# A change to a kernel

A Trainium2 kernel in Tile for eight cores. Each change is traced through the code before it is run; then its result is given, and at the end why.

## The inputs

From the reference program:

~~~python
D_MODEL = 2048
BATCH = 1
SEQ = 256
DEPTH = 1
PLE_DIM = 256
ATTN_HEADS = 8
ATTN_HEAD_DIM = 128
ATTN_BLOCK = 128
MLSTM_HEADS = 4
MLSTM_QK_DIM = 128
MLSTM_V_DIM = 256
MLSTM_CHUNK = 64
CONV_WIDTH = 4
ATTN_WIDTH = ATTN_HEADS * ATTN_HEAD_DIM
MLSTM_QK_WIDTH = MLSTM_HEADS * MLSTM_QK_DIM
MLSTM_WIDTH = MLSTM_HEADS * MLSTM_V_DIM
MIX_WIDTH = ATTN_WIDTH + MLSTM_WIDTH
D_FF = -(-8 * D_MODEL // (3 * 256)) * 256
IN_WIDTHS = (ATTN_WIDTH, ATTN_WIDTH, ATTN_WIDTH, ATTN_HEADS,
             MLSTM_QK_WIDTH, MLSTM_QK_WIDTH, MLSTM_WIDTH, MLSTM_HEADS, MLSTM_HEADS, MLSTM_WIDTH)
IN_COLS = sum(IN_WIDTHS)
EPS = 1e-6
kernel_name = 'fox_mlstm_parallel_hybrid_block'
_first_inputs = setup_float32
_narrow_inputs = setup_float32
~~~

The reference program's inputs, by name, type and shape, before any split over the cores:

~~~text
x: bfloat16 [1, 256, 2048]
p: bfloat16 [1, 1, 256, 256]
w_norm_mix: bfloat16 [1, 2048]
w_in: bfloat16 [1, 2048, 6160]
fox_f_bias: bfloat16 [1, 8]
q_norm_w: bfloat16 [1, 128]
k_norm_w: bfloat16 [1, 128]
mlstm_conv_w: bfloat16 [1, 4, 1024]
mlstm_conv_b: bfloat16 [1, 1024]
mlstm_i_bias: bfloat16 [1, 4]
mlstm_f_bias: bfloat16 [1, 4]
mlstm_out_norm_w: bfloat16 [1, 1024]
w_out: bfloat16 [1, 2048, 2048]
w_norm_ffn: bfloat16 [1, 2048]
w_ffn_gate: bfloat16 [1, 2048, 5632]
w_ffn_up: bfloat16 [1, 2048, 5632]
w_ffn_down: bfloat16 [1, 5632, 2048]
w_norm_ple: bfloat16 [1, 2048]
w_ple_gate: bfloat16 [1, 2048, 2048]
w_ple_proj: bfloat16 [1, 256, 2048]
w_ple_post_norm: bfloat16 [1, 2048]
~~~

## The kernel

This version passes the check below.

~~~python
import concourse.bass as bass
from concourse import mybir
from concourse.replica_groups import get_hbm_peer
BF = mybir.dt.bfloat16
F32 = mybir.dt.float32
ALU = mybir.AluOpType
ACTF = mybir.ActivationFunctionType
AX = mybir.AxisListType
GROUPS = [list(range(8))]
EPS = 1e-6
QS = 128 ** -0.5
BIG = 1e30
D = 2048
NFF = 704
def input_shard_spec():
    c = ("core_a", "core_b", "hbm")
    q = ("hbm", "core_a", "core_b")
    pair = ("core_a", "core_b")
    return {
        "x": (None, None, "hbm"),
        "w_norm_mix": (None, "hbm"),
        "w_in": (None, "hbm", None),
        "fox_f_bias": (None, c),
        "mlstm_i_bias": (None, pair),
        "mlstm_f_bias": (None, pair),
        "mlstm_out_norm_w": (None, c),
        "w_out": (None, None, q),
        "w_norm_ffn": (None, q),
        "w_ffn_gate": (None, None, c),
        "w_ffn_up": (None, None, c),
        "w_ffn_down": (None, c, None),
        "w_norm_ple": (None, q),
        "w_ple_gate": (None, None, q),
        "w_ple_proj": (None, None, q),
        "w_ple_post_norm": (None, q),
    }
class InOrder:
    def __init__(self, tc, eng):
        self.tc, self.eng, self.last = tc, eng, None
    def __getattr__(self, name):
        fn = getattr(self.eng, name)
        def call(*a, **k):
            one = fn(*a, **k)
            ins = getattr(one, "ins", None)
            if ins is not None:
                if self.last is not None:
                    self.tc.add_manual_dep(ins, self.last, mybir.DependencyInfo(mybir.DependencyClass.NoSync,
                                                                                mybir.DependencyReason.DATA))
                self.last = ins.name
            return one
        return call
def kernel(tc, ins, outs):
    nc = tc.nc
    out = outs[0][0]
    V, A, PE, GP, SP = nc.vector, nc.scalar, nc.tensor, nc.gpsimd, nc.sync
    with tc.sbuf_pool(name="sb", bufs=1) as sb, tc.sbuf_pool(name="wk", bufs=2) as wk, tc.sbuf_pool(name="ov", bufs=1) as ov, \
            tc.psum_pool(name="ps", bufs=6) as ps, tc.psum_pool(name="pt", bufs=2) as pt:
        def T(name, shape, dt=F32):
            return sb.tile(shape, dt, name=name)
        def O(name, kb, shape, dt=F32):
            return ov.tile(shape, dt, name=name, offset=int(kb * 1024))
        def P(name, shape=(128, 512), dt=F32):
            return ps.tile(list(shape), dt, name=name, tag="acc")
        def PT(name, shape, dt=BF):
            return pt.tile(list(shape), dt, name=name, tag="tp")
        mm = PE.matmul
        tsl = [slice(0, 128), slice(128, 256)]
        rvg = T("rvg", [128, 8])
        rvq = [T(f"rvq{t}", [128, 2, 1, 128]) for t in range(2)]
        rvm = [T(f"rvm{t}", [128, 2, 128]) for t in range(2)]
        rvv = [T(f"rvv{t}", [128, 2, 1, 128]) for t in range(2)]
        rvo = [T(f"rvo{t}", [128, 1, 128]) for t in range(2)]
        m1 = [T(f"m1{h}", [128, 258], BF) for h in range(2)]
        e1 = [T(f"e1{h}", [128, 8, 258], BF) for h in range(2)]
        m2 = [T(f"m2{h}", [128, 260], BF) for h in range(2)]
        e2 = [T(f"e2{h}", [128, 8, 260], BF) for h in range(2)]
        m3 = [T(f"m3{h}", [128, 8, 256], BF) for h in range(2)]
        e3 = [T(f"e3{h}", [128, 8, 256], BF) for h in range(2)]
        m4 = [T(f"m4{h}", [128, 258], BF) for h in range(2)]
        m5 = [T(f"m5{h}", [128, 256], BF) for h in range(2)]
        shared = [rvg[:]] + [r[:] for r in rvq + rvm + rvv + rvo + e1 + e2 + e3]
        with tc.collective(replica_groups=GROUPS, shared_outs=shared, sems=19) as cc:
            body(tc, ins, out, T, O, P, PT, wk, cc, rvg, rvq, rvm, rvv, rvo, m1, e1, m2, e2, m3, e3, m4, m5)
def body(tc, ins, out, T, O, P, PT, wk, cc, rvg, rvq, rvm, rvv, rvo, m1, e1, m2, e2, m3, e3, m4, m5):
    nc = tc.nc
    GP, SP = nc.gpsimd, nc.sync
    V, A, PE = (InOrder(tc, e) for e in (nc.vector, nc.scalar, nc.tensor))
    mm = PE.matmul
    tsl = [slice(0, 128), slice(128, 256)]
    def swap(i, dst, src):
        for arm in tc.SwitchCoreId([mybir.EngineType.Pool]):
            pr = get_hbm_peer(arm.pa)
            cc.remote_dma(dst, src, remote_sem=cc.sems[i], pid=pr.peer_pid, routing_id=pr.peer_routing_id,
                          dma_engine_mask=pr.peer_dma_mask)
        cc.wait_inc(cc.sems[i], 16, acquire=[dst], expected_ns=1500)
    hist = []
    NOSYNC = mybir.DependencyInfo(mybir.DependencyClass.NoSync, mybir.DependencyReason.DATA)
    SYNC = mybir.DependencyInfo(mybir.DependencyClass.Sync, mybir.DependencyReason.DATA)
    def bulk(dst, src, after=None, depth=3):
        one = SP.dma_start(out=dst, in_=src)
        if hist:
            tc.add_manual_dep(one.ins, hist[-1], NOSYNC)
        if len(hist) >= depth:
            tc.add_manual_dep(one.ins, hist[-depth], SYNC)
        if after is not None:
            tc.add_manual_dep(one.ins, after, SYNC)
        hist.append(one.ins.name)
    xsrc = ins["x"][0].rearrange("(t p) d -> p t d", p=128)
    x = O("x", 24, [128, 2, 1024], BF)
    prm = T("prm", [8, 128], BF)
    bias = T("bias", [128, 3], BF)
    prm2 = T("prm2", [13, 128], BF)
    A.dma_start(out=prm[:], in_=ins["w_norm_mix"][0].rearrange("(k p) -> k p", p=128))
    for t in range(2):
        SP.dma_start(out=x[:, t, :], in_=xsrc[:, t, :])
    pid = SP.partition_id()
    j2 = pid // 2
    bA = (nc.scalar.partition_id() + 1) % 2
    pidV = nc.vector.partition_id()
    bV, jV = pidV % 2, pidV // 2
    nc.scalar.preload_act_table_set("natural_log_exp_and_others")
    wsrc = ins["w_in"][0].rearrange("(k p) c -> p k c", p=128)
    wb = {}
    woff = {"aq": 0, "ak": 4, "mq": 8, "mk": 10, "mv": 12, "av": 16, "mo": 20}
    wg = T("wg", [128, 8, 4], BF)
    for nm, off, n in (("aq", j2 * 256, 256), ("ak", j2 * 256 + 1024, 256), ("mq", j2 * 128 + 3080, 128),
                       ("mk", j2 * 128 + 3592, 128), ("mv", j2 * 256 + 4104, 256), ("av", j2 * 256 + 2048, 256),
                       ("mo", j2 * 256 + 5136, 256)):
        wb[nm] = O("w_" + nm, woff[nm], [128, 8, n], BF)
        bulk(wb[nm][:], wsrc[:, :, bass.ds(off, n)])
        if nm == "aq":
            for i, goff in enumerate((pid + 3072, j2 + 5132, j2 + 5128, j2 * 2 + (pid + 1) % 2 + 3072)):
                SP.dma_start(out=wg[:, :, i:i + 1], in_=wsrc[:, :, bass.ds(goff, 1)])
    pin = T("pin", [128, 2, 256], BF)
    bulk(pin[:], ins["p"][0, 0].rearrange("(t p) d -> p t d", p=128))
    wpp = T("wpp", [128, 2, 256], BF)
    bulk(wpp[:], ins["w_ple_proj"][0].rearrange("(k p) c -> p k c", p=128))
    wo = T("wo", [128, 16, 256], BF)
    wosrc = ins["w_out"][0].rearrange("(k p) c -> p k c", p=128)
    for i in range(2):
        bulk(wo[:, 8 * i:8 * i + 8, :], wosrc[:, 8 * i:8 * i + 8, :])
    rows = T("rows", [128, 3, 256], BF)
    for i, nm in enumerate(("w_norm_ffn", "w_norm_ple", "w_ple_post_norm")):
        bulk(rows[:, i, :], ins[nm][0:1, :].partition_broadcast(128))
    gsrc = ins["w_ffn_gate"][0].rearrange("(k p) c -> p k c", p=128)
    usrc = ins["w_ffn_up"][0].rearrange("(k p) c -> p k c", p=128)
    wgu = []
    for c0, n in ((0, 256), (256, 256), (512, 192)):
        wgu.append(T(f"wgu{len(wgu)}", [128, 16, 2, n], BF))
    def load_gu(i, k, **how):
        c0, n = ((0, 256), (256, 256), (512, 192))[i]
        bulk(wgu[i][:, k:k + 8, 0, :], gsrc[:, k:k + 8, c0:c0 + n], **how)
        bulk(wgu[i][:, k:k + 8, 1, :], usrc[:, k:k + 8, c0:c0 + n])
    load_gu(0, 0)
    ident = T("ident", [128, 128])
    GP.memset(ident[:], 1.0)
    GP.affine_select(ident[:], ident[:], pattern=[[-1, 128]], compare_op=ALU.is_equal, fill=0.0, base=0,
                     channel_multiplier=1)
    identb = T("identb", [128, 128], BF)
    V.tensor_copy(identb[:], ident[:])
    ones = T("ones", [128, 128])
    V.memset(ones[:], 1.0)
    onesb = T("onesb", [128, 128], BF)
    V.memset(onesb[:], 1.0 / 128)
    onecb = T("onecb", [128, 1], BF)
    V.memset(onecb[:], 1.0)
    zrow = T("zrow", [128, 128])
    V.memset(zrow[:], 0.0)
    nhalf = T("nhalf", [128, 8])
    V.memset(nhalf[:], -0.5)
    pidG = GP.partition_id()
    hdG = (pidG // 2) * 128
    GP.dma_start(out=bias[:, 0:1], in_=ins["fox_f_bias"][0:1, 0:1].partition_broadcast(128))
    GP.dma_start(out=bias[:, 1:2], in_=ins["mlstm_f_bias"][0:1, 0:1].partition_broadcast(128))
    GP.dma_start(out=bias[:, 2:3], in_=ins["mlstm_i_bias"][0:1, 0:1].partition_broadcast(128))
    uext = T("uext", [128, 256])
    nuext = T("nuext", [128, 256])
    GP.memset(uext[:], 1.0)
    GP.affine_select(uext[:, 0:128], uext[:, 0:128], pattern=[[1, 128]], compare_op=ALU.is_ge, fill=0.0, base=0,
                     channel_multiplier=-1)
    for s_ in range(2):
        GP.dma_start(out=prm2[3 + 4 * s_:7 + 4 * s_, :], in_=ins["mlstm_conv_w"][0][:, bass.ds(hdG + 512 * s_, 128)])
        GP.dma_start(out=prm2[11 + s_:12 + s_, :], in_=ins["mlstm_conv_b"][0:1, bass.ds(hdG + 512 * s_, 128)])
    GP.dma_start(out=prm2[0:1, :], in_=ins["q_norm_w"][0:1, :])
    GP.dma_start(out=prm2[1:2, :], in_=ins["k_norm_w"][0:1, :])
    GP.dma_start(out=prm2[2:3, :], in_=ins["mlstm_out_norm_w"][0:1, :])
    maskp = T("maskp", [128, 128])
    GP.memset(maskp[:], 0.0)
    GP.affine_select(maskp[:], maskp[:], pattern=[[1, 128]], compare_op=ALU.is_ge, fill=BIG, base=0,
                     channel_multiplier=-1)
    maskb = T("maskb", [128, 128], BF)
    GP.memset(maskb[:], 0.0)
    GP.affine_select(maskb[:], maskb[:], pattern=[[-1, 128]], compare_op=ALU.is_ge, fill=-BIG, base=0,
                     channel_multiplier=1)
    up = T("up", [128, 2, 259], BF)
    GP.memset(up[:], 0.0)
    wu = P("wu")
    for i in range(28):
        mm(wu[:, 0:128], identb[:], identb[:], start=True, stop=True)
    prp = PT("prp", [128, 33])
    PE.transpose(prp[:, 0:8], prm[0:8, :], identb[0:8, 0:8])
    wcol = T("wcol", [128, 8])
    V.tensor_copy(wcol[:], prp[:, 0:8])
    ssx = T("ssx", [128, 2])
    V.scalar_tensor_tensor(m3[0][:, 0:4, :].rearrange("p a b -> p (a b)"), x[:, 0, :], 1.0, x[:, 0, :], ALU.mult, ALU.mult, accum_out=ssx[:, 0:1])
    xhi = O("xhi", 28, [128, 8, 256], BF)
    xlo = O("xlo", 32, [128, 8, 256], BF)
    for i in range(2):
        tp = PT("xt", [128, 4, 256])
        for t in range(2):
            for k in range(4):
                kk = 4 * i + k
                PE.transpose(tp[:, k, tsl[t]], x[:, t, kk * 128:(kk + 1) * 128], identb[:])
        for k in range(4):
            kk = 4 * i + k
            A.activation(xhi[:, kk, :], tp[:, k, :], ACTF.Copy, scale=wcol[:, kk:kk + 1])
        for k in range(4):
            kk = 4 * i + k
            V.scalar_tensor_tensor(xlo[:, kk, :], tp[:, k, :], wcol[:, kk:kk + 1], xhi[:, kk, :], ALU.mult,
                                   ALU.subtract)
    A.activation(m3[1][:, 0:4, :].rearrange("p a b -> p (a b)"), x[:, 1, :], ACTF.Square, accum_out=ssx[:, 1:2])
    V.tensor_scalar(nuext[:], uext[:], -1.0, None, op0=ALU.mult)
    sg = T("sg", [128, 2, 4])
    gpd = {}
    def proj_gates():
        gp = P("gp")
        for xx in (xhi, xlo):
            for t in range(2):
                for k in range(8):
                    mm(gp[:, 4 * t:4 * t + 4], xx[:, k, tsl[t]], wg[:, k, :], start=(t == 0 and xx is xhi and k == 0),
                       stop=(t == 1 and xx is xlo and k == 7))
        gpv = gpd[0] = gp[:, 0:8].rearrange("p (t c) -> p t c", t=2)
        V.tensor_copy(sg[:, :, 0:1], gpv[:, :, 3:4])
        V.tensor_copy(sg[:, :, 1:3], gpv[:, :, 1:3])
        V.tensor_copy(sg[:, :, 3:4], ssx[:].rearrange("p (t c) -> p t c", c=1))
        swap(0, rvg[:], sg[:].rearrange("p t c -> p (t c)"))
    psq, psm, psv, pso = {}, {}, {}, {}
    def proj_qk(t, i):
        nm = ("aq", "ak")[i]
        if i == 0:
            psq[t] = P("p_qk", [128, 2, 2, 128])
        p_ = psq[t]
        for xx in (xhi, xlo):
            for h in range(2):
                for k in range(8):
                    mm(p_[:, i, h, :], wb[nm][:, k, h * 128:(h + 1) * 128], xx[:, k, tsl[t]],
                       start=(i == 0 and h == 0 and xx is xhi and k == 0), stop=(i == 1 and h == 1 and xx is xlo and k == 7))
        if i == 1:
            s_ = wk.tile([128, 2, 1, 128], F32, name="sq_")
            A.copy(s_[:], p_[:, :, bass.ds(bA, 1), :])
            swap(1 + 4 * t, rvq[t][:], s_[:])
    def proj_mqk(t):
        p_ = psm[t] = P("p_mqk", [128, 2, 128])
        for i, nm in enumerate(("mq", "mk")):
            for k in range(8):
                mm(p_[:, i, :], wb[nm][:, k, :], xhi[:, k, tsl[t]], start=(k == 0), stop=(k == 7))
        s_ = wk.tile([128, 2, 128], F32, name="sm_")
        A.copy(s_[:], p_[:])
        swap(2 + 4 * t, rvm[t][:], s_[:])
    def proj_v(t):
        p_ = psv[t] = P("p_v", [128, 2, 2, 128])
        for i, nm in enumerate(("mv", "av")):
            for k in range(8):
                mm(p_[:, i, :, :].rearrange("p h c -> p (h c)"), xhi[:, k, tsl[t]], wb[nm][:, k, :], start=(k == 0), stop=(k == 7))
        s_ = wk.tile([128, 2, 1, 128], F32, name="sv_")
        A.copy(s_[:], p_[:, :, bass.ds(bA, 1), :])
        swap(3 + 4 * t, rvv[t][:], s_[:])
    def proj_o(t):
        p_ = pso[t] = P("p_o", [128, 2, 128])
        for h in range(2):
            for k in range(8):
                mm(p_[:, h, :], wb["mo"][:, k, h * 128:(h + 1) * 128], xhi[:, k, tsl[t]], start=(k == 0), stop=(k == 7))
        s_ = wk.tile([128, 1, 128], F32, name="so_")
        A.copy(s_[:], p_[:, bass.ds(bA, 1), :])
        swap(4 + 4 * t, rvo[t][:], s_[:])
    pc = T("pc", [128, 13])
    wqs = T("wqs", [128, 1])
    hcb = T("hcb", [128, 2])
    dg = T("dg", [128, 8, 128], BF)
    def params():
        prp2 = PT("prp2", [128, 33])
        PE.transpose(prp2[:, 0:13], prm2[:], identb[0:13, 0:13])
        V.tensor_copy(pc[:], prp2[:, 0:13])
        V.tensor_scalar(wqs[:], pc[:, 0:1], QS, None, op0=ALU.mult)
        V.tensor_scalar(hcb[:], pc[:, 11:13], -1.0, None, op0=ALU.mult)
        for j in range(8):
            V.tensor_scalar(dg[:, j, :], identb[:], pc[:, 3 + j:4 + j], None, op0=ALU.mult)
    msx = T("msx", [128, 2])
    emsx = T("emsx", [128, 2])
    rstd = T("rstd", [128, 2])
    gt = T("gt", [128, 2, 3])
    lf = T("lf", [128, 2, 2])
    dgr = T("dgr", [128, 2, 128])
    dge = T("dge", [128, 2, 128])
    def gates():
        rv = rvg[:].rearrange("p (t c) -> p t c", t=2)
        V.tensor_tensor(msx[:].rearrange("p (t c) -> p t c", c=1), ssx[:].rearrange("p (t c) -> p t c", c=1), rv[:, :, 3:4], ALU.add)
        V.tensor_scalar(msx[:], msx[:], 1.0 / D, EPS, op0=ALU.mult, op1=ALU.add)
        lnx = T("lnx", [128, 2])
        A.activation(lnx[:], msx[:], ACTF.Ln)
        A.activation(rstd[:], lnx[:], ACTF.Exp, scale=-0.5)
        gs_ = T("gsum", [128, 2, 3])
        V.tensor_tensor(gs_[:], gpd[0][:, :, 0:3], rv[:, :, 0:3], ALU.add)
        V.tensor_scalar(emsx[:], msx[:], EPS, None, op0=ALU.mult)
        for t in range(2):
            V.scalar_tensor_tensor(gt[:, t, :], gs_[:, t, :], rstd[:, t:t + 1], bias[:], ALU.mult, ALU.add)
        gab = T("gab", [128, 2, 2])
        A.activation(gab[:], gt[:, :, 0:2], ACTF.Abs)
        gex = T("gex", [128, 2, 2])
        A.activation(gex[:], gab[:], ACTF.Exp, scale=-1.0)
        gln = T("gln", [128, 2, 2])
        A.activation(gln[:], gex[:], ACTF.Ln, bias=1.0)
        for t in range(2):
            V.tensor_scalar(dgr[:, t, :], ident[:], rstd[:, t:t + 1], None, op0=ALU.mult)
            V.tensor_scalar(dge[:, t, :], ident[:], emsx[:, t:t + 1], None, op0=ALU.mult)
        V.scalar_tensor_tensor(lf[:], gt[:, :, 0:2], 0.0, gln[:], ALU.min, ALU.subtract)
    def bc(ap):
        return ap.to_broadcast([128, 128])
    rrow = T("rrow", [128, 256])
    acol = T("acol", [128, 2])
    mrow = T("mrow", [128, 256])
    enm = T("enm", [128, 256])
    wt = [T("wt0", [128, 1, 128]), T("wt1", [128, 2, 128])]
    def rowscale():
        rrp = P("rrp")
        for t in range(2):
            mm(rrp[:, tsl[t]], ones[:], dgr[:, t, :], start=True, stop=True)
        V.tensor_copy(rrow[:], rrp[:, 0:256])
    def mgates(t):
        ap_ = P("arp")
        f_ = lambda s: bc(lf[:, s, 1:2])
        a, fr = ap_[:, 0:128], ap_[:, 128:256]
        if t == 0:
            mm(a, f_(0), nuext[:, 0:128], start=True, stop=False)
            mm(a, bc(gt[:, 0, 2:3]), ident[:], start=False, stop=True)
            mm(fr, f_(0), uext[:, 0:128], start=True, stop=True)
            mm(ap_[:, 256:257], uext[:, 0:128], lf[:, 0, 1:2], start=True, stop=True)
        else:
            mm(a, f_(0), nuext[:, 128:256], start=True, stop=False)
            mm(a, f_(1), nuext[:, 0:128], start=False, stop=False)
            mm(a, bc(gt[:, 1, 2:3]), ident[:], start=False, stop=True)
            mm(fr, f_(0), uext[:, 128:256], start=True, stop=False)
            mm(fr, f_(1), uext[:, 0:128], start=False, stop=True)
            mm(ap_[:, 256:257], ones[:], lf[:, 0, 1:2], start=True, stop=False)
            mm(ap_[:, 256:257], uext[:, 0:128], lf[:, 1, 1:2], start=False, stop=True)
        V.tensor_tensor(acol[:, t:t + 1], gt[:, t, 2:3], ap_[:, 256:257], ALU.subtract)
        mr = mrow[:, tsl[t]]
        V.tensor_tensor_scan(mr, a, zrow[:], 0.0 if t == 0 else mrow[:, 127:128], ALU.max, ALU.max)
        V.tensor_tensor(enm[:, tsl[t]], fr, mr, ALU.add)
        A.activation(enm[:, tsl[t]], enm[:, tsl[t]], ACTF.Exp, scale=-1.0)
        if t == 1:
            A.activation(wt[1][:, 0, :], mr, ACTF.Exp, scale=-1.0, bias=acol[:, 0:1])
        V.tensor_tensor(wt[t][:, t, :], mr, maskp[:], ALU.add)
        A.activation(wt[t][:, t, :], wt[t][:, t, :], ACTF.Exp, scale=-1.0, bias=acol[:, t:t + 1])
    def put_stat(m, c, s_):
        V.tensor_copy(m[:, c:c + 1], s_)
        V.tensor_tensor(m[:, c + 1:c + 2], s_, m[:, c:c + 1], ALU.subtract)
    qk = T("qk", [128, 2, 256])
    def qk_norm(t):
        qr = wk.tile([128, 2, 128], F32, name="qr")
        V.tensor_tensor(qr[:].rearrange("p i (o c) -> p i o c", o=1), psq[t][:, :, bass.ds(bV, 1), :], rvq[t][:], ALU.add)
        sq = wk.tile([128, 2, 128], BF, name="sq")
        A.activation(sq[:], qr[:], ACTF.Square)
        qp = P("qp", [128, 2, 128])
        for i in range(2):
            mm(qp[:, i, :], ones[:], dge[:, t, :], start=True, stop=False)
            mm(qp[:, i, :], onesb[:], sq[:, i, :], start=False, stop=True)
        rq = wk.tile([128, 2, 128], F32, name="rq")
        A.activation(rq[:], qp[:], ACTF.Ln)
        A.activation(rq[:], rq[:], ACTF.Exp, scale=-0.5)
        for i in range(2):
            V.scalar_tensor_tensor(qk[:, i, tsl[t]], qr[:, i, :], wqs[:] if i == 0 else pc[:, 1:2], rq[:, i, :],
                                   ALU.mult, ALU.mult)
    vm = T("vm", [128, 2, 128])
    va = T("va", [128, 2, 128], BF)
    def v_sum(t):
        vs = wk.tile([128, 2, 128], F32, name="vs")
        V.tensor_tensor(vs[:].rearrange("p i (o c) -> p i o c", o=1), psv[t][:, :, bass.ds(bV, 1), :], rvv[t][:], ALU.add)
        A.activation(vm[:, t, :], vs[:, 0, :], ACTF.Copy, scale=rstd[:, t:t + 1])
        A.activation(va[:, t, :], vs[:, 1, :], ACTF.Copy, scale=rstd[:, t:t + 1])
    atn = {}
    def attn_logits(t):
        n = 128 * (t + 1)
        lp = P("lp")
        mm(lp[:, 0:n], bc(lf[:, 0, 0:1]), nuext[:, 0:n], start=True, stop=False)
        if t == 1:
            mm(lp[:, 128:256], bc(lf[:, 1, 0:1]), nuext[:, 0:128], start=False, stop=False)
        mm(lp[:, t * 128:n], identb[:], maskb[:], start=False, stop=False)
        mm(lp[:, 0:n], qk[:, 0, tsl[t]], qk[:, 1, 0:n], start=False, stop=True)
        nmx = wk.tile([128, 1], F32, name="nmx")
        V.tensor_reduce(nmx[:], lp[:, 0:n], axis=AX.X, op=ALU.max, negate=True)
        pr = wk.tile([128, 256], F32, name="pr")
        rs = wk.tile([128, 1], F32, name="rs")
        A.activation(pr[:, 0:n], lp[:, 0:n], ACTF.Exp, bias=nmx[:], accum_out=rs[:])
        V.reciprocal(rs[:], rs[:])
        pb = wk.tile([128, 256], BF, name="pb")
        V.tensor_scalar(pb[:, 0:n], pr[:, 0:n], rs[:], None, op0=ALU.mult)
        atn[t] = pb
    def attn_pt(t):
        pb = atn[t]
        ptt = PT("ptt", [128, 2, 128])
        for s in range(t + 1):
            PE.transpose(ptt[:, s, :], pb[:, s * 128:(s + 1) * 128], identb[:])
        pbt = wk.tile([128, 2, 128], BF, name="pbt")
        V.tensor_copy(pbt[:, 0:t + 1, :], ptt[:, 0:t + 1, :])
        atn[t] = pbt
    def attn_pv(t):
        pbt = atn[t]
        op = P("op")
        for s in range(t + 1):
            mm(op[:, 0:128], va[:, s, :], pbt[:, s, :], start=(s == 0), stop=(s == t))
        A.copy(m1[t][:, 0:128], op[:, 0:128])
    mqk = T("mqk", [128, 2, 256], BF)
    st = [T("st0", [128, 1, 128]), T("st1", [128, 2, 128])]
    hm = T("hm", [128, 256])
    def conv(t):
        us = wk.tile([128, 2, 128], F32, name="us")
        V.tensor_tensor(us[:], psm[t][:], rvm[t][:], ALU.add)
        V.tensor_tensor(up[:, :, 3 + 128 * t:131 + 128 * t], us[:], rrow[:, tsl[t]].rearrange("p (o c) -> p o c", o=1).to_broadcast([128, 2, 128]), ALU.mult)
        zp = P("zp", [128, 2, 128])
        for i in range(2):
            for j in range(4):
                mm(zp[:, i, :], dg[:, 4 * i + j, :], up[:, i, j + 128 * t:j + 128 * t + 128], start=(j == 0), stop=(j == 3))
        th = wk.tile([128, 2, 128], F32, name="th")
        for i in range(2):
            A.activation(th[:, i, :], zp[:, i, :], ACTF.Exp, scale=-1.0, bias=hcb[:, i:i + 1])
        V.tensor_scalar(th[:], th[:], 1e18, None, op0=ALU.min)
        A.activation(th[:], th[:], ACTF.Ln, bias=1.0)
        A.activation(th[:], th[:], ACTF.Exp, scale=-1.0)
        for i in range(2):
            V.scalar_tensor_tensor(mqk[:, i, tsl[t]], zp[:, i, :], pc[:, 11 + i:12 + i], th[:, i, :], ALU.add, ALU.mult)
    def scores(t):
        sp = P("sp", [128, 2, 128])
        for s in range(t + 1):
            mm(sp[:, s, :], mqk[:, 1, tsl[s]], mqk[:, 0, tsl[t]], start=True, stop=True)
        V.scalar_tensor_tensor(st[t][:], sp[:, 0:t + 1, :], QS, wt[t][:], ALU.mult, ALU.mult)
    def numden(t):
        nd = P("nd", [128, 2, 128])
        for s in range(t + 1):
            mm(nd[:, 0, :], ones[:], st[t][:, s, :], start=(s == 0), stop=(s == t))
        for s in range(t + 1):
            mm(nd[:, 1, :], vm[:, s, :], st[t][:, s, :], start=(s == 0), stop=(s == t))
        hden = wk.tile([128, 128], F32, name="hden")
        V.tensor_tensor(hden[:], nd[:, 0, :], enm[:, tsl[t]], ALU.max)
        V.scalar_tensor_tensor(hden[:], nd[:, 0, :], -1.0, hden[:], ALU.mult, ALU.max)
        V.reciprocal(hden[:], hden[:])
        V.tensor_tensor(hm[:, tsl[t]], nd[:, 1, :], hden[:], ALU.mult)
        hsq = wk.tile([128, 128], BF, name="hsq")
        A.activation(hsq[:], hm[:, tsl[t]], ACTF.Square)
        return hsq
    def ogate(t):
        mog = wk.tile([128, 128], F32, name="mog")
        V.tensor_tensor(mog[:].rearrange("p (o c) -> p o c", o=1), pso[t][:, bass.ds(bV, 1), :], rvo[t][:], ALU.add)
        V.tensor_tensor(mog[:], mog[:], rrow[:, tsl[t]], ALU.mult)
        A.activation(mog[:], mog[:], ACTF.Exp, scale=-1.0)
        V.tensor_scalar(mog[:], mog[:], 1e18, None, op0=ALU.min)
        A.activation(mog[:], mog[:], ACTF.Ln, bias=1.0)
        A.activation(mog[:], mog[:], ACTF.Exp, scale=-1.0)
        return mog
    def mout(t, hsq, mog):
        ssp = P("ssp")
        mm(ssp[:, 0:1], hsq[:], onecb[:], start=True, stop=True)
        V.scalar_tensor_tensor(m1[t][:, 128:256], hm[:, tsl[t]], pc[:, 2:3], mog[:], ALU.mult, ALU.mult)
        put_stat(m1[t], 256, ssp[:, 0:1])
    er = T("er", [128, 2, 256])
    xs = T("xs", [128, 2, 256], BF)
    def ebranch():
        V.tensor_copy(xs[:], x[:, :, bass.ds(jV * 256, 256)])
        ptp = PT("ptp", [128, 2, 256])
        for t in range(2):
            for k in range(2):
                PE.transpose(ptp[:, k, tsl[t]], pin[:, t, k * 128:(k + 1) * 128], identb[:])
        pT = T("pT", [128, 2, 256], BF)
        A.copy(pT[:], ptp[:])
        for t in range(2):
            ep = P("ep")
            for k in range(2):
                mm(ep[:, 0:256], pT[:, k, tsl[t]], wpp[:, k, :], start=(k == 0), stop=(k == 1))
            A.copy(er[:, t, :], ep[:, 0:256])
            junk2 = wk.tile([128, 256], F32, name="junk2", tag="junk")
            ess = wk.tile([128, 1], F32, name="ess")
            A.activation(junk2[:], er[:, t, :], ACTF.Square, accum_out=ess[:])
            put_stat(m2[t], 258, ess[:])
    def bcast(i, dst, src):
        cc.remote_dma_broadcast_einops(dst, src[:], remote_sem=cc.sems[9 + i], repeat="R p f -> S p R f")
        cc.wait_inc(cc.sems[9 + i], 16, acquire=[dst])
    def a2a(i, dst, src):
        n_ = cc.remote_dma_broadcast_einops(dst[:], src[:], remote_sem=cc.sems[9 + i], rearrange="R p S f -> S p R f")
        cc.wait_inc(cc.sems[9 + i], n_, acquire=[dst[:]])
    def kslot(e, k):
        kb = k // 2
        return e[:, (kb % 4) * 2 + kb // 4, (k % 2) * 128:(k % 2) * 128 + 128]
    def qblk(r):
        return (r % 2) * 4 + r // 2
    def stat(name, ap, cnt, n_, act_=False):
        r = T(name, [128, n_])
        V.tensor_scalar(r[:], ap, 1.0 / cnt, EPS, op0=ALU.mult, op1=ALU.add)
        if act_:
            A.activation(r[:], r[:], ACTF.Ln)
            A.activation(r[:], r[:], ACTF.Exp, scale=-0.5)
        else:
            GP.tensor_tensor(r[:], r[:], nhalf[:, 0:n_], ALU.pow)
        return r
    x2 = T("x2", [128, 2, 256])
    ew = T("ew", [128, 2, 256])
    rb = T("rb", [128, 2, 128])
    def half_out(h):
        e = e1[h]
        mst = wk.tile([128, 4], F32, name="mst")
        one = nc.vector.tensor_reduce(mst[:], e[:, :, 256:258].rearrange("p (j t) x -> p j t x", t=2), axis=AX.XY, op=ALU.add)
        tc.add_manual_dep(one.ins, V.last, NOSYNC)
        V.last = one.ins.name
        rm = stat(f"rm{h}", mst[:], 256, 4, h == 0)
        pa = P("pa")
        for r in range(8):
            mm(pa[:, 0:256], e[:, r, 0:128], wo[:, r, :], start=(r == 0), stop=(r == 7))
        V.tensor_tensor(x2[:, h, :], pa[:, 0:256], xs[:, h, :], ALU.add)
        for j in range(4):
            pj = P("pj")
            for i in range(2):
                r = 2 * j + i
                mm(pj[:, 0:256], e[:, r, 128:256], wo[:, 8 + r, :], start=(i == 0), stop=(i == 1))
            V.scalar_tensor_tensor(x2[:, h, :], pj[:, 0:256], rm[:, j:j + 1], x2[:, h, :], ALU.mult, ALU.add)
        return one.ins.name
    def send_x2(h):
        send_norm(x2[:, h, :], rows[:, 0, :], m2[h])
        bcast(2 + h, e2[h][:], m2[h])
    def send_norm(src, wrow, m):
        xw = wk.tile([128, 256], BF, name="xw")
        V.tensor_tensor(xw[:], src, wrow, ALU.mult)
        junk3 = wk.tile([128, 256], F32, name="junk3", tag="junk")
        ss = wk.tile([128, 1], F32, name="ss")
        A.activation(junk3[:], src, ACTF.Square, accum_out=ss[:])
        tp = PT("tp2", [128, 256])
        for i in range(2):
            PE.transpose(tp[:, i * 128:(i + 1) * 128], xw[:, i * 128:(i + 1) * 128], identb[:])
        V.tensor_copy(m[:, 0:256], tp[:])
        put_stat(m, 256, ss[:])
    def rowstat(name, e):
        s = wk.tile([128, 1], F32, name="s_" + name)
        V.tensor_reduce(s[:], e[:, :, 256:258], axis=AX.XY, op=ALU.add)
        return stat(name, s[:], D, 1)
    act = O("act", 24, [128, 2, 6, 128], BF)
    def gu_scale(h):
        e = e2[h]
        r2 = rowstat(f"r2{h}", e)
        dgx = wk.tile([128, 128], F32, name="dgx")
        V.tensor_scalar(dgx[:], ident[:], r2[:], None, op0=ALU.mult)
        rp = P("rp")
        mm(rp[:, 0:128], ones[:], dgx[:], start=True, stop=True)
        V.tensor_copy(rb[:, h, :], rp[:, 0:128])
        ess = wk.tile([128, 1], F32, name="ess2")
        V.tensor_reduce(ess[:], e[:, :, 258:260], axis=AX.XY, op=ALU.add)
        re = stat(f"re{h}", ess[:], D, 1)
        V.tensor_scalar(re[:], re[:], 0.5, None, op0=ALU.mult)
        V.scalar_tensor_tensor(ew[:, h, :], er[:, h, :], re[:], rows[:, 2, :], ALU.mult, ALU.mult)
    def gu_tile(h, j):
        e = e2[h]
        gu = P("gu", [128, 2, 128])
        gs = wk.tile([128, 2, 128], F32, name="gs")
        sl = wk.tile([128, 128], F32, name="sl")
        ex = lambda k: kslot(e, k)
        w, c = wgu[j // 2], (j % 2) * 128
        for i in range(2):
            for k in range(16):
                mm(gu[:, i, :], w[:, k, i, c:c + 128], ex(k), start=(k == 0), stop=(k == 15))
            if i == 0 and j == 0:
                gu_scale(h)
        V.tensor_tensor(gs[:], gu[:], rb[:, h:h + 1, :].to_broadcast([128, 2, 128]), ALU.mult)
        A.activation(sl[:], gs[:, 0, :], ACTF.Silu)
        V.tensor_tensor(act[:, h, j, :], sl[:], gs[:, 1, :], ALU.mult)
    def gu_last(h):
        e = e2[h]
        w = wgu[2][:].rearrange("p k i c -> p k (i c)")
        gu = P("gu", [128, 3, 128])
        gs = wk.tile([128, 3, 128], F32, name="gs3")
        sl = wk.tile([128, 2, 128], F32, name="sl2")
        for i in range(3):
            for k in range(16):
                mm(gu[:, i, :], w[:, k, i * 128:(i + 1) * 128], kslot(e, k),
                   start=(k == 0), stop=(k == 15))
        V.tensor_tensor(gs[:], gu[:], rb[:, h:h + 1, :].to_broadcast([128, 3, 128]), ALU.mult)
        A.activation(sl[:], gs[:, 0:2, :], ACTF.Silu)
        V.tensor_tensor(act[0:64, h, 4, :], sl[0:64, 0, :], gs[64:128, 1, :], ALU.mult)
        V.tensor_tensor(act[64:128, h, 4, :], sl[64:128, 0, :], gs[0:64, 2, :], ALU.mult)
        V.tensor_tensor(act[0:64, h, 5, :], sl[0:64, 1, :], gs[64:128, 2, :], ALU.mult)
    def down(h, c):
        dp = P("dp")
        for j in range(6):
            kk = 128 if j < 5 else 64
            mm(dp[:], act[0:kk, h, j, :], wd[0:kk, j, c * 512:(c + 1) * 512], start=(j == 0), stop=(j == 5))
        b = c // 2
        j0 = 2 * (c % 2)
        dst = m3[h][:].rearrange("p (j b) f -> p b j f", b=2)[:, b, j0:j0 + 2, :]
        src = dp[:].rearrange("p (j f) -> p j f", j=2)
        if c % 2 == 0:
            A.copy(dst, src)
        else:
            V.tensor_copy(dst, src)
    x3 = T("x3", [128, 2, 256])
    def half_x3(h):
        xp = P("xp")
        for r in range(8):
            mm(xp[:, 0:256], identb[:], e3[h][:, r, :], start=(r == 0), stop=(r == 7))
        V.tensor_tensor(x3[:, h, :], xp[:, 0:256], x2[:, h, :], ALU.add)
        send_norm(x3[:, h, :], rows[:, 1, :], m4[h])
        bcast(6 + h, e2[h][:, :, 0:258], m4[h])
    def half_ple(h):
        e = e2[h]
        zp = P("zp2")
        for k in range(16):
            mm(zp[:, 0:256], kslot(e, k), wpg[:, k, :], start=(k == 0), stop=(k == 15))
        r3 = rowstat(f"r3{h}", e)
        V.tensor_scalar(r3[:], r3[:], 0.5, None, op0=ALU.mult)
        tg = wk.tile([128, 256], F32, name="tg")
        A.activation(tg[:], zp[:, 0:256], ACTF.Tanh, scale=r3[:])
        V.scalar_tensor_tensor(tg[:], tg[:], 1.0, ew[:, h, :], ALU.add, ALU.mult)
        V.tensor_tensor(m5[h][:], tg[:], x3[:, h, :], ALU.add)
        bcast(8 + h, e1[h][:, :, 0:256], m5[h])
        for b in range(2):
            eng = SP if b == 0 else A
            eng.dma_start(out=out[h * 128:(h + 1) * 128, b * 1024:(b + 1) * 1024].rearrange("p (j f) -> p j f", j=4),
                          in_=e1[h][:].rearrange("p (j b) f -> p b j f", b=2)[:, b, :, 0:256])
    proj_qk(0, 0)
    proj_gates()
    proj_qk(0, 1)
    params()
    proj_mqk(0)
    proj_v(0)
    gates()
    proj_o(0)
    rowscale()
    mgates(0)
    proj_qk(1, 0)
    qk_norm(0)
    proj_qk(1, 1)
    conv(0)
    attn_logits(0)
    proj_mqk(1)
    v_sum(0)
    scores(0)
    attn_pt(0)
    proj_v(1)
    mog = ogate(0)
    hsq = numden(0)
    attn_pv(0)
    proj_o(1)
    mout(0, hsq, mog)
    bcast(0, e1[0][:], m1[0])
    mgates(1)
    qk_norm(1)
    conv(1)
    ebranch()
    attn_logits(1)
    v_sum(1)
    scores(1)
    got = half_out(0)
    load_gu(0, 8, after=got)
    load_gu(1, 0)
    load_gu(1, 8)
    load_gu(2, 0)
    load_gu(2, 8)
    attn_pt(1)
    hsq = numden(1)
    send_x2(0)
    mog = ogate(1)
    attn_pv(1)
    mout(1, hsq, mog)
    bcast(1, e1[1][:], m1[1])
    wd = O("wd", 0, [128, 6, D], BF)
    dsrc = ins["w_ffn_down"][0]
    for i in range(5):
        bulk(wd[:, i, :], dsrc[i * 128:(i + 1) * 128, :])
    bulk(wd[0:64, 5, :], dsrc[640:704, :])
    wpg = O("wpg", 28, [128, 16, 256], BF)
    pgsrc = ins["w_ple_gate"][0].rearrange("(k p) c -> p k c", p=128)
    for i in range(2):
        bulk(wpg[:, 8 * i:8 * i + 8, :], pgsrc[:, 8 * i:8 * i + 8, :])
    gu_tile(0, 0)
    gu_tile(0, 1)
    half_out(1)
    gu_tile(0, 2)
    send_x2(1)
    gu_tile(0, 3)
    gu_last(0)
    for j in range(4):
        gu_tile(1, j)
    gu_last(1)
    for c in range(4):
        down(0, c)
    a2a(4, e3[0], m3[0])
    down(1, 0)
    down(1, 1)
    half_x3(0)
    down(1, 2)
    down(1, 3)
    a2a(5, e3[1], m3[1])
    half_ple(0)
    half_x3(1)
    half_ple(1)
~~~

## The check

Each version is built for the chip and then run in the instruction-level simulator with its race detector on. The run must end, and the outputs must be finite and agree with the reference within bounds. A version can fail by a data race, a semaphore race, a deadlock, NaN or inf, wrong values, a read of memory that it has not written, or a refusal by the build. The simulator fills memory that was never written with NaN and refuses most reads of bytes that still belong to an earlier tile. Tile gives a tile its slot at its first write; tiles of one tag take their slots in the order in which the code first writes them, while other ready work may be reordered; a deadlock over slots is found when the kernel is built.

## Change 1, to the kernel above

~~~diff
--- before.py
+++ after.py
@@ -72,8 +72,8 @@
         rvo = [T(f"rvo{t}", [128, 1, 128]) for t in range(2)]
         m1 = [T(f"m1{h}", [128, 258], BF) for h in range(2)]
         e1 = [T(f"e1{h}", [128, 8, 258], BF) for h in range(2)]
-        m2 = [T(f"m2{h}", [128, 260], BF) for h in range(2)]
-        e2 = [T(f"e2{h}", [128, 8, 260], BF) for h in range(2)]
+        m2 = [T(f"m2{h}", [128, 258 + 4 * h], BF) for h in range(2)]
+        e2 = [T(f"e2{h}", [128, 8, 258 + 4 * h], BF) for h in range(2)]
         m3 = [T(f"m3{h}", [128, 8, 256], BF) for h in range(2)]
         e3 = [T(f"e3{h}", [128, 8, 256], BF) for h in range(2)]
         m4 = [T(f"m4{h}", [128, 258], BF) for h in range(2)]
@@ -245,34 +245,43 @@
                 for k in range(8):
                     mm(p_[:, i, h, :], wb[nm][:, k, h * 128:(h + 1) * 128], xx[:, k, tsl[t]],
                        start=(i == 0 and h == 0 and xx is xhi and k == 0), stop=(i == 1 and h == 1 and xx is xlo and k == 7))
-        if i == 1:
-            s_ = wk.tile([128, 2, 1, 128], F32, name="sq_")
-            A.copy(s_[:], p_[:, :, bass.ds(bA, 1), :])
-            swap(1 + 4 * t, rvq[t][:], s_[:])
+                if i == 1 and h == 1 and xx is xlo:
+                    s_ = wk.tile([128, 2, 1, 128], F32, name="sq_")
+                    A.copy(s_[:], p_[:, :, bass.ds(bA, 1), :])
+                    swap(1 + 4 * t, rvq[t][:], s_[:])
+                yield
     def proj_mqk(t):
         p_ = psm[t] = P("p_mqk", [128, 2, 128])
         for i, nm in enumerate(("mq", "mk")):
             for k in range(8):
                 mm(p_[:, i, :], wb[nm][:, k, :], xhi[:, k, tsl[t]], start=(k == 0), stop=(k == 7))
-        s_ = wk.tile([128, 2, 128], F32, name="sm_")
-        A.copy(s_[:], p_[:])
-        swap(2 + 4 * t, rvm[t][:], s_[:])
+            if i == 1:
+                s_ = wk.tile([128, 2, 128], F32, name="sm_")
+                A.copy(s_[:], p_[:])
+                swap(2 + 4 * t, rvm[t][:], s_[:])
+            yield
     def proj_v(t):
         p_ = psv[t] = P("p_v", [128, 2, 2, 128])
         for i, nm in enumerate(("mv", "av")):
             for k in range(8):
                 mm(p_[:, i, :, :].rearrange("p h c -> p (h c)"), xhi[:, k, tsl[t]], wb[nm][:, k, :], start=(k == 0), stop=(k == 7))
-        s_ = wk.tile([128, 2, 1, 128], F32, name="sv_")
-        A.copy(s_[:], p_[:, :, bass.ds(bA, 1), :])
-        swap(3 + 4 * t, rvv[t][:], s_[:])
+                if k == 3:
+                    yield
+            if i == 1:
+                s_ = wk.tile([128, 2, 1, 128], F32, name="sv_")
+                A.copy(s_[:], p_[:, :, bass.ds(bA, 1), :])
+                swap(3 + 4 * t, rvv[t][:], s_[:])
+            yield
     def proj_o(t):
         p_ = pso[t] = P("p_o", [128, 2, 128])
         for h in range(2):
             for k in range(8):
                 mm(p_[:, h, :], wb["mo"][:, k, h * 128:(h + 1) * 128], xhi[:, k, tsl[t]], start=(k == 0), stop=(k == 7))
-        s_ = wk.tile([128, 1, 128], F32, name="so_")
-        A.copy(s_[:], p_[:, bass.ds(bA, 1), :])
-        swap(4 + 4 * t, rvo[t][:], s_[:])
+            if h == 1:
+                s_ = wk.tile([128, 1, 128], F32, name="so_")
+                A.copy(s_[:], p_[:, bass.ds(bA, 1), :])
+                swap(4 + 4 * t, rvo[t][:], s_[:])
+            yield
     pc = T("pc", [128, 13])
     wqs = T("wqs", [128, 1])
     hcb = T("hcb", [128, 2])
@@ -356,15 +365,18 @@
         V.tensor_copy(m[:, c:c + 1], s_)
         V.tensor_tensor(m[:, c + 1:c + 2], s_, m[:, c:c + 1], ALU.subtract)
     qk = T("qk", [128, 2, 256])
-    def qk_norm(t):
-        qr = wk.tile([128, 2, 128], F32, name="qr")
+    tmp = {}
+    def qkn1(t):
+        qr = tmp["qr", t] = wk.tile([128, 2, 128], F32, name="qr")
         V.tensor_tensor(qr[:].rearrange("p i (o c) -> p i o c", o=1), psq[t][:, :, bass.ds(bV, 1), :], rvq[t][:], ALU.add)
         sq = wk.tile([128, 2, 128], BF, name="sq")
         A.activation(sq[:], qr[:], ACTF.Square)
-        qp = P("qp", [128, 2, 128])
+        qp = tmp["qp", t] = P("qp", [128, 2, 128])
         for i in range(2):
             mm(qp[:, i, :], ones[:], dge[:, t, :], start=True, stop=False)
             mm(qp[:, i, :], onesb[:], sq[:, i, :], start=False, stop=True)
+    def qkn2(t):
+        qr, qp = tmp["qr", t], tmp["qp", t]
         rq = wk.tile([128, 2, 128], F32, name="rq")
         A.activation(rq[:], qp[:], ACTF.Ln)
         A.activation(rq[:], rq[:], ACTF.Exp, scale=-0.5)
@@ -373,20 +385,26 @@
                                    ALU.mult, ALU.mult)
     vm = T("vm", [128, 2, 128])
     va = T("va", [128, 2, 128], BF)
+    xs = T("xs", [128, 2, 256], BF)
+    def xslice():
+        V.tensor_copy(xs[:], x[:, :, bass.ds(jV * 256, 256)])
     def v_sum(t):
         vs = wk.tile([128, 2, 128], F32, name="vs")
         V.tensor_tensor(vs[:].rearrange("p i (o c) -> p i o c", o=1), psv[t][:, :, bass.ds(bV, 1), :], rvv[t][:], ALU.add)
         A.activation(vm[:, t, :], vs[:, 0, :], ACTF.Copy, scale=rstd[:, t:t + 1])
         A.activation(va[:, t, :], vs[:, 1, :], ACTF.Copy, scale=rstd[:, t:t + 1])
     atn = {}
-    def attn_logits(t):
+    def lg1(t):
         n = 128 * (t + 1)
-        lp = P("lp")
+        lp = tmp["lp", t] = P("lp")
         mm(lp[:, 0:n], bc(lf[:, 0, 0:1]), nuext[:, 0:n], start=True, stop=False)
         if t == 1:
             mm(lp[:, 128:256], bc(lf[:, 1, 0:1]), nuext[:, 0:128], start=False, stop=False)
         mm(lp[:, t * 128:n], identb[:], maskb[:], start=False, stop=False)
         mm(lp[:, 0:n], qk[:, 0, tsl[t]], qk[:, 1, 0:n], start=False, stop=True)
+    def lg2(t):
+        n = 128 * (t + 1)
+        lp = tmp["lp", t]
         nmx = wk.tile([128, 1], F32, name="nmx")
         V.tensor_reduce(nmx[:], lp[:, 0:n], axis=AX.X, op=ALU.max, negate=True)
         pr = wk.tile([128, 256], F32, name="pr")
@@ -413,20 +431,25 @@
     mqk = T("mqk", [128, 2, 256], BF)
     st = [T("st0", [128, 1, 128]), T("st1", [128, 2, 128])]
     hm = T("hm", [128, 256])
-    def conv(t):
+    def cv1(t):
         us = wk.tile([128, 2, 128], F32, name="us")
         V.tensor_tensor(us[:], psm[t][:], rvm[t][:], ALU.add)
         V.tensor_tensor(up[:, :, 3 + 128 * t:131 + 128 * t], us[:], rrow[:, tsl[t]].rearrange("p (o c) -> p o c", o=1).to_broadcast([128, 2, 128]), ALU.mult)
-        zp = P("zp", [128, 2, 128])
+    def cvz(t):
+        zp = tmp["zp", t] = P("zp", [128, 2, 128])
         for i in range(2):
             for j in range(4):
                 mm(zp[:, i, :], dg[:, 4 * i + j, :], up[:, i, j + 128 * t:j + 128 * t + 128], start=(j == 0), stop=(j == 3))
-        th = wk.tile([128, 2, 128], F32, name="th")
+    def cv2(t):
+        zp = tmp["zp", t]
+        th = tmp["th", t] = wk.tile([128, 2, 128], F32, name="th")
         for i in range(2):
             A.activation(th[:, i, :], zp[:, i, :], ACTF.Exp, scale=-1.0, bias=hcb[:, i:i + 1])
         V.tensor_scalar(th[:], th[:], 1e18, None, op0=ALU.min)
         A.activation(th[:], th[:], ACTF.Ln, bias=1.0)
         A.activation(th[:], th[:], ACTF.Exp, scale=-1.0)
+    def cv3(t):
+        zp, th = tmp["zp", t], tmp["th", t]
         for i in range(2):
             V.scalar_tensor_tensor(mqk[:, i, tsl[t]], zp[:, i, :], pc[:, 11 + i:12 + i], th[:, i, :], ALU.add, ALU.mult)
     def scores(t):
@@ -434,38 +457,39 @@
         for s in range(t + 1):
             mm(sp[:, s, :], mqk[:, 1, tsl[s]], mqk[:, 0, tsl[t]], start=True, stop=True)
         V.scalar_tensor_tensor(st[t][:], sp[:, 0:t + 1, :], QS, wt[t][:], ALU.mult, ALU.mult)
-    def numden(t):
-        nd = P("nd", [128, 2, 128])
+    def nd1(t):
+        nd = tmp["nd", t] = P("nd", [128, 2, 128])
         for s in range(t + 1):
             mm(nd[:, 0, :], ones[:], st[t][:, s, :], start=(s == 0), stop=(s == t))
         for s in range(t + 1):
             mm(nd[:, 1, :], vm[:, s, :], st[t][:, s, :], start=(s == 0), stop=(s == t))
+    def nd2(t):
+        nd = tmp["nd", t]
         hden = wk.tile([128, 128], F32, name="hden")
         V.tensor_tensor(hden[:], nd[:, 0, :], enm[:, tsl[t]], ALU.max)
         V.scalar_tensor_tensor(hden[:], nd[:, 0, :], -1.0, hden[:], ALU.mult, ALU.max)
         V.reciprocal(hden[:], hden[:])
         V.tensor_tensor(hm[:, tsl[t]], nd[:, 1, :], hden[:], ALU.mult)
-        hsq = wk.tile([128, 128], BF, name="hsq")
+        hsq = tmp["hsq", t] = wk.tile([128, 128], BF, name="hsq")
         A.activation(hsq[:], hm[:, tsl[t]], ACTF.Square)
-        return hsq
-    def ogate(t):
-        mog = wk.tile([128, 128], F32, name="mog")
+    def og1(t):
+        mog = tmp["mog", t] = wk.tile([128, 128], F32, name="mog")
         V.tensor_tensor(mog[:].rearrange("p (o c) -> p o c", o=1), pso[t][:, bass.ds(bV, 1), :], rvo[t][:], ALU.add)
         V.tensor_tensor(mog[:], mog[:], rrow[:, tsl[t]], ALU.mult)
+    def og2(t):
+        mog = tmp["mog", t]
         A.activation(mog[:], mog[:], ACTF.Exp, scale=-1.0)
         V.tensor_scalar(mog[:], mog[:], 1e18, None, op0=ALU.min)
         A.activation(mog[:], mog[:], ACTF.Ln, bias=1.0)
         A.activation(mog[:], mog[:], ACTF.Exp, scale=-1.0)
-        return mog
-    def mout(t, hsq, mog):
+    def mout(t):
+        hsq, mog = tmp["hsq", t], tmp["mog", t]
         ssp = P("ssp")
         mm(ssp[:, 0:1], hsq[:], onecb[:], start=True, stop=True)
         V.scalar_tensor_tensor(m1[t][:, 128:256], hm[:, tsl[t]], pc[:, 2:3], mog[:], ALU.mult, ALU.mult)
         put_stat(m1[t], 256, ssp[:, 0:1])
     er = T("er", [128, 2, 256])
-    xs = T("xs", [128, 2, 256], BF)
     def ebranch():
-        V.tensor_copy(xs[:], x[:, :, bass.ds(jV * 256, 256)])
         ptp = PT("ptp", [128, 2, 256])
         for t in range(2):
             for k in range(2):
@@ -480,7 +504,7 @@
             junk2 = wk.tile([128, 256], F32, name="junk2", tag="junk")
             ess = wk.tile([128, 1], F32, name="ess")
             A.activation(junk2[:], er[:, t, :], ACTF.Square, accum_out=ess[:])
-            put_stat(m2[t], 258, ess[:])
+            put_stat(m2[1], 258 + 2 * t, ess[:])
     def bcast(i, dst, src):
         cc.remote_dma_broadcast_einops(dst, src[:], remote_sem=cc.sems[9 + i], repeat="R p f -> S p R f")
         cc.wait_inc(cc.sems[9 + i], 16, acquire=[dst])
@@ -549,11 +573,13 @@
         rp = P("rp")
         mm(rp[:, 0:128], ones[:], dgx[:], start=True, stop=True)
         V.tensor_copy(rb[:, h, :], rp[:, 0:128])
-        ess = wk.tile([128, 1], F32, name="ess2")
-        V.tensor_reduce(ess[:], e[:, :, 258:260], axis=AX.XY, op=ALU.add)
-        re = stat(f"re{h}", ess[:], D, 1)
-        V.tensor_scalar(re[:], re[:], 0.5, None, op0=ALU.mult)
-        V.scalar_tensor_tensor(ew[:, h, :], er[:, h, :], re[:], rows[:, 2, :], ALU.mult, ALU.mult)
+    def eweight():
+        for t in range(2):
+            ess = wk.tile([128, 1], F32, name="ess2")
+            V.tensor_reduce(ess[:], e2[1][:, :, 258 + 2 * t:260 + 2 * t], axis=AX.XY, op=ALU.add)
+            re = stat(f"re{t}", ess[:], D, 1)
+            V.tensor_scalar(re[:], re[:], 0.5, None, op0=ALU.mult)
+            V.scalar_tensor_tensor(ew[:, t, :], er[:, t, :], re[:], rows[:, 2, :], ALU.mult, ALU.mult)
     def gu_tile(h, j):
         e = e2[h]
         gu = P("gu", [128, 2, 128])
@@ -621,39 +647,65 @@
             eng = SP if b == 0 else A
             eng.dma_start(out=out[h * 128:(h + 1) * 128, b * 1024:(b + 1) * 1024].rearrange("p (j f) -> p j f", j=4),
                           in_=e1[h][:].rearrange("p (j b) f -> p b j f", b=2)[:, b, :, 0:256])
-    proj_qk(0, 0)
+    def run(g):
+        for _ in g:
+            pass
+    def second():
+        for g in (proj_qk(1, 0), proj_qk(1, 1), proj_mqk(1), proj_v(1), proj_o(1)):
+            yield from g
+    rest = second()
+    def fill(n):
+        for _ in range(n):
+            next(rest, None)
+    run(proj_qk(0, 0))
+    params()
     proj_gates()
-    proj_qk(0, 1)
-    params()
-    proj_mqk(0)
-    proj_v(0)
+    run(proj_qk(0, 1))
     gates()
-    proj_o(0)
+    xslice()
+    run(proj_mqk(0))
+    run(proj_v(0))
     rowscale()
+    qkn1(0)
     mgates(0)
-    proj_qk(1, 0)
-    qk_norm(0)
-    proj_qk(1, 1)
-    conv(0)
-    attn_logits(0)
-    proj_mqk(1)
+    run(proj_o(0))
+    cv1(0)
+    cvz(0)
+    qkn2(0)
+    fill(1)
+    cv2(0)
+    lg1(0)
+    lg2(0)
+    fill(3)
+    cv3(0)
     v_sum(0)
     scores(0)
+    og1(0)
+    fill(2)
     attn_pt(0)
-    proj_v(1)
-    mog = ogate(0)
-    hsq = numden(0)
+    og2(0)
+    nd1(0)
+    nd2(0)
+    fill(2)
     attn_pv(0)
-    proj_o(1)
-    mout(0, hsq, mog)
+    fill(3)
+    mout(0)
     bcast(0, e1[0][:], m1[0])
     mgates(1)
-    qk_norm(1)
-    conv(1)
-    ebranch()
-    attn_logits(1)
+    qkn1(1)
+    fill(3)
+    cv1(1)
+    cvz(1)
+    qkn2(1)
+    fill(4)
+    cv2(1)
+    lg1(1)
     v_sum(1)
+    lg2(1)
+    cv3(1)
     scores(1)
+    og1(1)
+    og2(1)
     got = half_out(0)
     load_gu(0, 8, after=got)
     load_gu(1, 0)
@@ -661,12 +713,13 @@
     load_gu(2, 0)
     load_gu(2, 8)
     attn_pt(1)
-    hsq = numden(1)
     send_x2(0)
-    mog = ogate(1)
+    nd1(1)
     attn_pv(1)
-    mout(1, hsq, mog)
+    nd2(1)
+    mout(1)
     bcast(1, e1[1][:], m1[1])
+    ebranch()
     wd = O("wd", 0, [128, 6, D], BF)
     dsrc = ins["w_ffn_down"][0]
     for i in range(5):
@@ -683,7 +736,9 @@
     send_x2(1)
     gu_tile(0, 3)
     gu_last(0)
-    for j in range(4):
+    gu_tile(1, 0)
+    eweight()
+    for j in range(1, 4):
         gu_tile(1, j)
     gu_last(1)
     for c in range(4):
~~~

### Trace

1. The diff, hunk by hunk.
 - `m2`/`e2`: widths 260, 260 become 258 (h=0) and 262 (h=1).
 - `proj_*`: become generators; copy and swap move inside the loops.
 - `qk_norm`, `attn_logits`, `conv`, `numden`, `ogate`: split in parts that share tiles through `tmp`.
 - `xs`: declared earlier, copied in `xslice`.
 - `ebranch`: writes `m2[1]` at `258 + 2 * t`.
 - `gu_scale`: loses its `ess2` part, which becomes `eweight`, reading `e2[1]`.
 - Schedule: `run`, `fill`, a new call order; `ebranch` after `bcast(1, ...)`, `eweight` after `gu_tile(1, 0)`.

2. Widths. Is every byte that travels written?
 - `m2[0]`: `send_norm` writes 0:256, then 256 and 257 by `put_stat`. That is all 258.
 - `m2[1]`: the same, plus 258, 259 (t=0) and 260, 261 (t=1). That is all 262.
 - `bcast(2 + h, e2[h][:], m2[h])` pairs [128, 258] with [128, 8, 258], and 262 with 262.
 - `send_x2(0)` now precedes `ebranch`, but carries no E statistic. `send_x2(1)` comes after `ebranch`, and Tile orders the DMA after the writes to `m2[1]`.
 - Space is level: 8·258·2 + 8·262·2 = 8320 bytes, as 2·4160 before.
 
 Every sent column has a writer.

3. Can a fast core's second broadcast overwrite E statistics still being read? `bcast(6 + h, e2[h][:, :, 0:258], m4[h])` writes columns 0:258. `eweight` reads `258 + 2 * t:260 + 2 * t`, so 258:262 of `e2[1]`: disjoint bytes.
 The other columns of `e2[h]` feed the gate matmuls and `rowstat`, hence `act`, hence `down(h, ...)`, hence `a2a(4 + h, ...)`. A core sends `m4[h]` only after `half_x3(h)` has consumed that exchange from all cores. Closed for h=0 and h=1.

4. Do the fills complete the second half, and each piece before its reader? In `proj_qk` the `yield` sits inside `for h`: 2·2 = 4 steps a call, so 8 for two. `proj_mqk` gives 2, `proj_v` 4 (k==3 and the end, for two i), `proj_o` 2. Total 16.
 Fills are 1, 3, 2, 2, 3, 3, 4; the running total is 1, 4, 6, 8, 11, 14, 18.
 - Step 8 ends `proj_qk(1, 1)`, swap 5 included, since the copy stands before the yield. `qkn1(1)` comes after total 11.
 - Steps 9 and 10 are `proj_mqk(1)`; `cv1(1)` comes after 14.
 - Steps 11 to 14 are `proj_v(1)`; `v_sum(1)` comes after 18.
 - Steps 15 and 16 are `proj_o(1)`; `og1(1)` comes after 18. The two surplus calls return None.
 
 No reader precedes its producer, and no `psq[1]`-like key is missing.

5. Accumulation flags across yields. `proj_qk` raises `start` once, for i=0, h=0, `xhi`, k=0. The tile is 2·2·128·4 = 2048 bytes, one whole bank. The Trainium skill's PSUM page says such a matmul clears bits in its own bank only, and that later matmuls overwrite where the bit is clear. The matmuls that slip between fills, such as `lg1(0)` between steps 1 and 2, write other tiles, hence other banks. In `proj_v` the yield at k==3 leaves a group open, but its bank gets no other `start` until i=1, when i=0 is complete. The sums stand.

6. Slots of tag `acc`, six of them, with PE, V and A each chained in code order. Live tiles by code order:
 - After `run(proj_v(0))`: p_qk0, p_mqk0, p_v0, three; gp was last read in `gates`. `rowscale` makes four, then three.
 - `qkn1(0)` reads p_qk0, then writes qp: three. `mgates(0)` peaks at four; `proj_o(0)` leaves four.
 - `cv1(0)` ends p_mqk0; `cvz(0)` gives p_v0, qp0, p_o0, zp0; `qkn2(0)` ends qp0.
 - `fill(1)` opens p_qk1: four. `lg1(0)` makes five: p_v0, p_o0, zp0, p_qk1, lp0. This is the peak.
 - `lg2`, `cv3`, `v_sum`, `og1` end lp0, zp0, p_v0, p_o0. Through `nd1(0)` and `attn_pv(0)` it stays at two or three.
 - `fill(3)` to 11 gives p_qk1, p_mqk1, p_v1; `mout(0)` and `mgates(1)` add one each briefly: four.
 - Second half: p_v1, zp1, p_o1, lp1 at `lg1(1)`: four.
 
 Five of six means no first write waits on a later instruction. No slot cycle exists.

7. `wk` has two slots a tag. Among the long spans are `qr` (qkn1 to qkn2), `th` (cv2 to cv3), `pb` (lg2 to attn_pt), `mog` (og1 to mout) and `hsq`; each has one tile per t, so two at most. `pt` has two slots: `prp2`, `ptt`, `tp2` and `ptp` are each consumed by the next copy. No wait arises there.

8. Overlays. `x` occupies 24 to 28 KiB and `act` 24 to 27. `xslice` reads `x` after `gates`, long before `act` is written in `gu_tile(0, 0)`; `xs` is first read in `half_out(0)`. `wd` covers 0 to 24 KiB, the seven weights; their last matmul is step 16, before `wd` is declared. `wpg` covers `xhi`/`xlo`, also done by then. No read falls on another tile's bytes.

9. Moved reads. `qkn2` and `cv2` use `wqs`, `pc`, `hcb`: `params()` now runs before `proj_gates`. `cv1`, `og1` use `rrow` from `rowscale`. `nd2` needs `enm` from `mgates`. `lg1(1)` needs both halves of `qk`, after `qkn2(1)`. `cvz(1)` reads `up` from column 128, written by `cv1(0)` and `cv1(1)`. `eweight` needs `er` from `ebranch` and `e2[1]` after its wait. `half_ple(0)` reads `ew` later. Each is written first.

10. Semaphores and cross-core order. Swaps keep order 0 to 8, each on its own `cc.sems[i]`, and broadcasts keep 9 to 18, each index used once. V blocks on swap 0 in `gates`, whose send hangs on V copies already ahead of it; swap 1's A copy precedes A's work in `gates`. Both peers run this same order, so neither waits for a send queued behind its own wait.

11. Weighing. Operands and engines are those of the split functions; nothing new touches PSUM from GpSimd, and `re` stays in SBUF. The riskiest new access is `eweight` reading `e2[1]` near the reuse by `bcast(7, ...)`; the slice `0:258` closes it. The forecast is a pass; the residual doubt is the remote broadcast at the new row widths.

Verdict before the run: it passes the check (chance of passing: 88 in 100).

### Result

The version passed the check.

## Why change 1 passed

A near version read memory that it had not written, or went out of bounds:

~~~text
concourse.bass_interp.WorkerFailure: Worker process crashed during simulation: 5 (exit code 1), 6 (exit code 1), 7 (exit code 1), 8 (exit code 1)
Worker 5 raised RuntimeError: Attempt to read data for sbuf tensor xs_328 (id: 92) accessed memory that's uninitialized
(The other workers' errors are in this exception's `raised`, and on stderr.)
~~~

From that version to this one:

~~~diff
--- before.py
+++ after.py
@@ -386,4 +386,7 @@
     vm = T("vm", [128, 2, 128])
     va = T("va", [128, 2, 128], BF)
+    xs = T("xs", [128, 2, 256], BF)
+    def xslice():
+        V.tensor_copy(xs[:], x[:, :, bass.ds(jV * 256, 256)])
     def v_sum(t):
         vs = wk.tile([128, 2, 128], F32, name="vs")
@@ -487,7 +490,5 @@
         put_stat(m1[t], 256, ssp[:, 0:1])
     er = T("er", [128, 2, 256])
-    xs = T("xs", [128, 2, 256], BF)
     def ebranch():
-        V.tensor_copy(xs[:], x[:, :, bass.ds(jV * 256, 256)])
         ptp = PT("ptp", [128, 2, 256])
         for t in range(2):
@@ -662,4 +663,5 @@
     run(proj_qk(0, 1))
     gates()
+    xslice()
     run(proj_mqk(0))
     run(proj_v(0))
~~~

Change 1 moves `ebranch()` behind `bcast(1, e1[1][:], m1[1])`. In the original kernel that call also held the only write of `xs`, and stood ahead of `half_out(0)`, which reads it in `V.tensor_tensor(x2[:, h, :], pa[:, 0:256], xs[:, h, :], ALU.add)`.

The change lifts the copy out into `xslice()` and calls it right after `gates()`. So `xs` is written before `half_out(0)`, and also before `act` reuses the bytes of `x` at 24 KiB.

The near version differs only in this: the copy stayed inside `ebranch`, with `xs` declared just above it, and no `xslice()` ran. Its message names `xs_328` as read while uninitialized. It names no reader, but the only reader is `half_out`, and `half_out(1)` follows `ebranch()`, so it was the call for h=0. Here no later write can feed the earlier read: Tile orders conflicting accesses to a tile as the code traces them, and that read had no writer to wait for.

The deciding rule, that a read of bytes never written fails, comes from the check's description and the message. On a chip (not run) the add would take whatever bytes SBUF held there.

The trace in hindsight. Step 8 decided it: `xslice` runs after `gates`, and "`xs` is first read in `half_out(0)`". Step 11 names the `eweight` read as riskiest; that one closes too, since 258:262 and 0:258 are disjoint.

One step has a false count. Step 6 says that through `nd1(0)` and `attn_pv(0)` the live tiles stay "at two or three". After `og1(0)` only p_qk1 is live, so `nd0` and then `op` make two, and it falls to one between. The peak of five of six slots recounts correctly, as do the 16 steps against 18 fills.

Two other statements are too wide. Step 1 says that `proj_*` become generators, but `proj_gates` is unchanged and is still called plainly. Step 7 says "No wait arises there", but the two-slot tag `tp` has more than two tiles, and here its third tile waits for the first one's slot; that wait is on instructions earlier in the code, so it closes no cycle.

The pass settles, in the simulator, the doubt of step 11 about broadcasts at widths 258 and 262.

To carry over. When a helper is moved later in a Tile kernel, list every tile it writes and find each one's first reader in the new code order; a write with an earlier reader has to be split out and left ahead of it, or the read has to be moved behind the write, as was done for the E statistics.
